# Filler matmuls on the tensor engine around the router, expert-indexing and final-sum phases

A Trainium2 kernel in raw Bass, reviewed for correctness before it was run.

## The reference

~~~python
import jax, jax.numpy as jnp
from jax import lax
import numpy as np
D_MODEL = 1024
BATCH = 1
SEQ = 512
DEPTH = 1
DEC_BATCH = 8
DEC_SEQ = 4
PAST_LEN = 4096
PAGE_SIZE = 128
D_RNN = D_MODEL
N_LRU_BLOCKS = 16
LRU_BLOCK = D_RNN // N_LRU_BLOCKS
LRU_CONV_W = 4
LRU_C = 8.0
D_CONV = D_MODEL
CONF_CONV_W = 31
N_EXPERTS = 16
N_GROUPS = 4
EXPERTS_PER_GROUP = N_EXPERTS // N_GROUPS
TOP_K = 2
D_EXPERT = D_MODEL // 2
N_IN = 2 * D_RNN + 2 * D_CONV + 2 * D_MODEL
SPLITS = [D_RNN, 2 * D_RNN, 2 * D_RNN + D_CONV, 2 * D_RNN + 2 * D_CONV, 2 * D_RNN + 2 * D_CONV + D_MODEL]
RMS_EPS = 1e-6
LN_EPS = 1e-5
kernel_name = 'hawk_conformer_moe_adaln_step'
def rmsnorm(x, g):
    xf = x.astype(jnp.float32)
    y = xf * lax.rsqrt(jnp.mean(xf * xf, axis=-1, keepdims=True) + RMS_EPS)
    return (y * g.astype(jnp.float32)).astype(x.dtype)
def layernorm(x, g, b):
    xf = x.astype(jnp.float32)
    mu = jnp.mean(xf, axis=-1, keepdims=True)
    xc = xf - mu
    var = jnp.mean(xc * xc, axis=-1, keepdims=True)
    y = xc * lax.rsqrt(var + LN_EPS) * g.astype(jnp.float32) + b.astype(jnp.float32)
    return y.astype(x.dtype)
def causal_dwconv(u, buf, w, b):
    width = w.shape[0]
    full = jnp.concatenate([buf.astype(u.dtype), u], axis=1)
    y = lax.conv_general_dilated(full, w[:, None, :].astype(u.dtype), window_strides=(1,),
                                 padding='VALID', dimension_numbers=('NWC', 'WIO', 'NWC'),
                                 feature_group_count=u.shape[-1])
    return y + b.astype(u.dtype), full[:, -(width - 1):]
def rg_lru(x, h0, start, wa, ba, wx, bx, lam):
    bsz, t_len, ch = x.shape
    f32 = jnp.float32
    xf = x.astype(f32)
    xb = xf.reshape(bsz, t_len, N_LRU_BLOCKS, LRU_BLOCK)
    r = jax.nn.sigmoid(jnp.einsum('bthi,hij->bthj', xb, wa.astype(f32)).reshape(bsz, t_len, ch) + ba.astype(f32))
    i = jax.nn.sigmoid(jnp.einsum('bthi,hij->bthj', xb, wx.astype(f32)).reshape(bsz, t_len, ch) + bx.astype(f32))
    log_a = -LRU_C * r * jax.nn.softplus(-lam.astype(f32))
    a = jnp.exp(log_a)
    mult = jnp.sqrt(-jnp.expm1(2.0 * log_a))
    reset = ((start + jnp.arange(t_len)) == 0)[None, :, None]
    a = jnp.where(reset, 0.0, a)
    mult = jnp.where(reset, 1.0, mult)
    bterm = mult * i * xf
    bterm = bterm.at[:, 0].add(a[:, 0] * h0.astype(f32))
    def comb(left, right):
        a1, b1 = left
        a2, b2 = right
        return a1 * a2, a2 * b1 + b2
    _, h = lax.associative_scan(comb, (a, bterm), axis=1)
    return h.astype(x.dtype), h[:, -1]
def moe(h, w_router, b_router, w_gate, w_up, w_down):
    bsz, t_len, d = h.shape
    hf = h.reshape(bsz * t_len, d)
    logits = hf.astype(jnp.float32) @ w_router.astype(jnp.float32) + b_router.astype(jnp.float32)
    probs = jax.nn.softmax(logits, axis=-1)
    grp_top, _ = lax.top_k(probs.reshape(-1, N_GROUPS, EXPERTS_PER_GROUP), TOP_K)
    grp = jnp.argmax(grp_top.sum(-1), axis=-1)
    in_grp = (jnp.arange(N_EXPERTS) // EXPERTS_PER_GROUP)[None, :] == grp[:, None]
    vals, idx = lax.top_k(jnp.where(in_grp, probs, -1.0), TOP_K)
    wts = vals / jnp.sum(vals, axis=-1, keepdims=True)
    combine = jnp.sum(jax.nn.one_hot(idx, N_EXPERTS, dtype=jnp.float32) * wts[..., None], axis=1)
    out = jnp.zeros(hf.shape, jnp.float32)
    for e in range(N_EXPERTS):
        ye = (jax.nn.silu(hf @ w_gate[e]) * (hf @ w_up[e])) @ w_down[e]
        out = out + combine[:, e:e + 1] * ye.astype(jnp.float32)
    return out.astype(h.dtype).reshape(bsz, t_len, d)
def layer(x, c, start, h0, lru_buf, conf_buf, w_ada, b_ada, g_mix, g_ffn, w_in, b_in,
          lru_conv_w, lru_conv_b, lru_wa, lru_ba, lru_wx, lru_bx, lru_lambda, w_lru_o,
          conf_conv_w, conf_conv_b, conf_ln_g, conf_ln_b, w_conf_o, w_out,
          w_router, b_router, w_gate, w_up, w_down):
    mod = jax.nn.silu(c) @ w_ada + b_ada
    sh1, sc1, gt1, sh2, sc2, gt2 = jnp.split(mod[:, None, :], 6, axis=-1)
    hm = rmsnorm(x, g_mix) * (1.0 + sc1) + sh1
    proj = hm @ w_in + b_in
    u_lru, gate_lru, conf_a, conf_b, bg_lru, bg_conf = jnp.split(proj, SPLITS, axis=-1)
    xc, new_lru_buf = causal_dwconv(u_lru, lru_buf, lru_conv_w, lru_conv_b)
    hseq, h_last = rg_lru(xc, h0, start, lru_wa, lru_ba, lru_wx, lru_bx, lru_lambda)
    out_a = (hseq * jax.nn.gelu(gate_lru)) @ w_lru_o
    glu = conf_a * jax.nn.sigmoid(conf_b)
    dc, new_conf_buf = causal_dwconv(glu, conf_buf, conf_conv_w, conf_conv_b)
    out_b = jax.nn.silu(layernorm(dc, conf_ln_g, conf_ln_b)) @ w_conf_o
    merged = jax.nn.sigmoid(bg_lru) * out_a + jax.nn.sigmoid(bg_conf) * out_b
    x = x + gt1 * (merged @ w_out)
    hf = rmsnorm(x, g_ffn) * (1.0 + sc2) + sh2
    x = x + gt2 * moe(hf, w_router, b_router, w_gate, w_up, w_down)
    return x, h_last, new_lru_buf, new_conf_buf
def setup_inputs(seed: int = 0) -> dict:
    key = jax.random.key(seed)
    ks = jax.random.split(key, 40)
    f32 = jnp.float32
    nrm = lambda k, s, sc: jax.random.normal(k, s, f32) * sc
    a0 = jax.random.uniform(ks[20], (DEPTH, D_RNN), f32, 0.9, 0.999)
    s = a0 ** (1.0 / LRU_C)
    lam = jnp.log(s) - jnp.log1p(-s)
    return {
        'x_prompt': nrm(ks[0], (BATCH, SEQ, D_MODEL), 1.0),
        'x_sample': nrm(ks[1], (DEC_BATCH, DEC_SEQ, D_MODEL), 1.0),
        'state_lru_h': nrm(ks[2], (DEPTH, DEC_BATCH, D_RNN), 0.5),
        'state_lru_conv': nrm(ks[3], (DEPTH, DEC_BATCH, LRU_CONV_W - 1, D_RNN), 1.0),
        'state_conf_conv': nrm(ks[4], (DEPTH, DEC_BATCH, CONF_CONV_W - 1, D_CONV), 1.0),
        'c_prompt': nrm(ks[5], (BATCH, D_MODEL), 1.0),
        'c_sample': nrm(ks[6], (DEC_BATCH, D_MODEL), 1.0),
        'w_ada': nrm(ks[7], (DEPTH, D_MODEL, 6 * D_MODEL), 0.5 * D_MODEL ** -0.5),
        'b_ada': nrm(ks[8], (DEPTH, 6 * D_MODEL), 0.02),
        'g_mix': 1.0 + nrm(ks[9], (DEPTH, D_MODEL), 0.05),
        'g_ffn': 1.0 + nrm(ks[10], (DEPTH, D_MODEL), 0.05),
        'w_in': nrm(ks[11], (DEPTH, D_MODEL, N_IN), D_MODEL ** -0.5),
        'b_in': nrm(ks[12], (DEPTH, N_IN), 0.02),
        'lru_conv_w': nrm(ks[13], (DEPTH, LRU_CONV_W, D_RNN), LRU_CONV_W ** -0.5),
        'lru_conv_b': nrm(ks[14], (DEPTH, D_RNN), 0.02),
        'lru_wa': nrm(ks[15], (DEPTH, N_LRU_BLOCKS, LRU_BLOCK, LRU_BLOCK), LRU_BLOCK ** -0.5),
        'lru_ba': nrm(ks[16], (DEPTH, D_RNN), 0.02),
        'lru_wx': nrm(ks[17], (DEPTH, N_LRU_BLOCKS, LRU_BLOCK, LRU_BLOCK), LRU_BLOCK ** -0.5),
        'lru_bx': nrm(ks[18], (DEPTH, D_RNN), 0.02),
        'lru_lambda': lam,
        'w_lru_o': nrm(ks[19], (DEPTH, D_RNN, D_MODEL), D_RNN ** -0.5),
        'conf_conv_w': nrm(ks[21], (DEPTH, CONF_CONV_W, D_CONV), CONF_CONV_W ** -0.5),
        'conf_conv_b': nrm(ks[22], (DEPTH, D_CONV), 0.02),
        'conf_ln_g': 1.0 + nrm(ks[23], (DEPTH, D_CONV), 0.05),
        'conf_ln_b': nrm(ks[24], (DEPTH, D_CONV), 0.02),
        'w_conf_o': nrm(ks[25], (DEPTH, D_CONV, D_MODEL), D_CONV ** -0.5),
        'w_out': nrm(ks[26], (DEPTH, D_MODEL, D_MODEL), D_MODEL ** -0.5),
        'w_router': nrm(ks[27], (D_MODEL, N_EXPERTS), D_MODEL ** -0.5),
        'b_router': nrm(ks[28], (N_EXPERTS,), 0.01),
        'w_gate': nrm(ks[29], (DEPTH, N_EXPERTS, D_MODEL, D_EXPERT), D_MODEL ** -0.5),
        'w_up': nrm(ks[30], (DEPTH, N_EXPERTS, D_MODEL, D_EXPERT), D_MODEL ** -0.5),
        'w_down': nrm(ks[31], (DEPTH, N_EXPERTS, D_EXPERT, D_MODEL), D_EXPERT ** -0.5),
        'g_final': 1.0 + nrm(ks[32], (D_MODEL,), 0.05),
    }
def reference(x_prompt, x_sample, state_lru_h, state_lru_conv, state_conf_conv, c_prompt, c_sample,
              w_ada, b_ada, g_mix, g_ffn, w_in, b_in, lru_conv_w, lru_conv_b, lru_wa, lru_ba,
              lru_wx, lru_bx, lru_lambda, w_lru_o, conf_conv_w, conf_conv_b, conf_ln_g, conf_ln_b,
              w_conf_o, w_out, w_router, b_router, w_gate, w_up, w_down, g_final):
    xp, xs = x_prompt, x_sample
    hp_list, lcp_list, ccp_list = [], [], []
    hs_list, lcs_list, ccs_list = [], [], []
    for l in range(DEPTH):
        lw = (w_ada[l], b_ada[l], g_mix[l], g_ffn[l], w_in[l], b_in[l], lru_conv_w[l], lru_conv_b[l],
              lru_wa[l], lru_ba[l], lru_wx[l], lru_bx[l], lru_lambda[l], w_lru_o[l],
              conf_conv_w[l], conf_conv_b[l], conf_ln_g[l], conf_ln_b[l], w_conf_o[l], w_out[l],
              w_router, b_router, w_gate[l], w_up[l], w_down[l])
        h0p = jnp.zeros((BATCH, D_RNN), jnp.float32)
        lbp = jnp.zeros((BATCH, LRU_CONV_W - 1, D_RNN), xp.dtype)
        cbp = jnp.zeros((BATCH, CONF_CONV_W - 1, D_CONV), xp.dtype)
        xp, hp, lcp, ccp = layer(xp, c_prompt, 0, h0p, lbp, cbp, *lw)
        xs, hs, lcs, ccs = layer(xs, c_sample, PAST_LEN, state_lru_h[l], state_lru_conv[l],
                                 state_conf_conv[l], *lw)
        hp_list.append(hp); lcp_list.append(lcp); ccp_list.append(ccp)
        hs_list.append(hs); lcs_list.append(lcs); ccs_list.append(ccs)
    y_prompt = rmsnorm(xp, g_final)
    y_sample = rmsnorm(xs, g_final)
    return (y_prompt, y_sample,
            jnp.stack(hp_list), jnp.stack(lcp_list), jnp.stack(ccp_list),
            jnp.stack(hs_list), jnp.stack(lcs_list), jnp.stack(ccs_list))
_drawn_inputs = setup_inputs
def setup_inputs(seed=0):
    import zlib
    import numpy as np
    out = dict(_drawn_inputs(seed))
    spreads = {}
    factors = {'lru_ba': 8.0, 'lru_bx': 6.71, 'conf_conv_b': 6.421, 'conf_ln_b': 8.0}
    for name, (base, spread) in spreads.items():
        noise = np.random.default_rng([zlib.crc32(name.encode()), seed]).standard_normal(out[name].shape)
        drawn = base * np.exp(spread * noise) if base else spread * noise
        out[name] = __import__('jax').numpy.asarray(drawn.astype(out[name].dtype))
    for name, factor in factors.items():
        out[name] = (out[name] * factor).astype(out[name].dtype)
    return out
~~~

## The kernel before

This version passed the check below.

Parts that the change does not touch are left out, as marked.

~~~python
from contextlib import ExitStack
import concourse.bass as bass
from concourse import mybir
F32 = mybir.dt.float32
F32R = mybir.dt.float32r
BF16 = mybir.dt.bfloat16
I32 = mybir.dt.int32
ALU = mybir.AluOpType
ACT = mybir.ActivationFunctionType
AX = mybir.AxisListType.X
P = 128
D = 1024
KC = D // P
TP = 512
NS, TS = 8, 4
TSAMP = NS * TS
T = TP + TSAMP
HALF = T // 2
NSEQ = 1 + NS
TILES = [P, P, P, P, TSAMP]
NT = len(TILES)
GC = 4
GW = GC * P
CT = 32
W3, W30 = 3, 30
NE, NG, EG = 16, 4, 4
DE = D // 2
CAP = P
MORE = (T - 1) // P
AHEAD = 3
EMPTY = 8
RAWS, SLOTS = 4, 4
XGS = 3
UNIT = 2 * D
MAX_OVER = 2 * T * 4 // (4 * P + 1)
RMS_EPS, LN_EPS = 1e-6, 1e-5
assert MORE == 4
R_LCONV, R_H0, R_CW, R_LW = 0, 24, 32, 63
R_CB, R_LNG, R_LNB, R_BA, R_BX, R_LAM, R_GMIX, R_LB, R_BIN = 67, 68, 69, 70, 71, 72, 73, 74, 75
R_BSH, R_BSC, R_C = 81, 82, 83
NVEC = 92
G_U, G_GATE, G_CA, G_CB, G_BL, G_BC = 0, 2, 4, 6, 8, 10
# ... lines 43 to 47 left out
def build(nc, a):
# ... lines 49 to 54 left out
    HW = GW // 2
    PIECE = KC * HW
    with ExitStack() as ctx:
        def sb(name, shape, dt=F32):
            return ctx.enter_context(nc.sbuf_tensor(name, shape, dt))
        def sem(name):
            return ctx.enter_context(nc.semaphore(name))
        with ExitStack() as under:
            under.enter_context(nc.sbuf_tensor("raw_place", [P, 2 * PIECE], F32))
            w_hi = under.enter_context(nc.sbuf_tensor("w_hi", [P, 2, KC, HW], F32R))
            w_lo = under.enter_context(nc.sbuf_tensor("w_lo", [P, 2, KC, HW], F32R))
        with ExitStack() as under:
            under.enter_context(nc.sbuf_tensor("unit_raw_place", [P, RAWS * UNIT], F32))
            slot_a = under.enter_context(nc.sbuf_tensor("slot_a", [P, 2, UNIT], F32R))
        ring_a = sb("ring_a", [P, 6 * PIECE])
        with ExitStack() as under:
            z_hi = under.enter_context(nc.sbuf_tensor("z_hi", [P, KC, T], F32R))
        with ExitStack() as under:
            slot_c = under.enter_context(nc.sbuf_tensor("slot_c", [P, SLOTS - 1, 2, UNIT], F32R))
        region_c = sb("region_c", [P, 13080])
        with ExitStack() as under:
            hm_hi = under.enter_context(nc.sbuf_tensor("hm_hi", [P, KC, T], F32R))
            z_lo = under.enter_context(nc.sbuf_tensor("z_lo", [P, KC, T], F32R))
        with ExitStack() as under:
            under.enter_context(nc.sbuf_tensor("x1_place", [P, 4352 + NT * D], F32))
            xgt_lo = under.enter_context(nc.sbuf_tensor("xgt_lo", [P, KC, P], F32R))
            hot = under.enter_context(nc.sbuf_tensor("hot", [P, T], F32R))
        region_b = sb("region_b", [P, 12288])
        with ExitStack() as under:
            hm_lo = under.enter_context(nc.sbuf_tensor("hm_lo", [P, KC, T], F32R))
        with ExitStack() as under:
            under.enter_context(nc.sbuf_tensor("xg_place", [P, 2 * D], F32))
            xgt_hi = under.enter_context(nc.sbuf_tensor("xgt_hi", [P, KC, P], F32R))
            under.enter_context(nc.sbuf_tensor("act_place", [P, DE], F32))
            act_hi = under.enter_context(nc.sbuf_tensor("act_hi", [P, DE // P, P], F32R))
            under.enter_context(nc.sbuf_tensor("yb_place", [P, 4 * D], F32))
            act_lo = under.enter_context(nc.sbuf_tensor("act_lo", [P, DE // P, P], F32R))
# ... lines 92 to 104 left out
        CH = 4 * GW
# ... lines 106 to 165 left out
        tri = sb("tri", [P, P], BF16)
        ones_b = sb("ones_b", [P, P], BF16)
        rt = sb("rt", [P, KC, NVEC])
        sct = sb("sct", [P, KC, CT])
# ... lines 170 to 191 left out
        ps = ctx.enter_context(nc.psum_tensor("ps", [P, 8, 512], F32))
        mod_scr = nc.dram_tensor("mod_scr", (NSEQ, 6 * D), F32, kind="Internal").ap()
        hf_scr = nc.dram_tensor("hf_scr", (T, D), F32, kind="Internal").ap()
        acc_scr = nc.dram_tensor("acc_scr", (T + CAP, D), F32, kind="Internal").ap()
# ... lines 196 to 438 left out
        LAST_DMAS = (1 + NS) + (1 + NS)
# ... lines 440 to 595 left out
        def _(pool):
# ... lines 597 to 603 left out
            g.affine_select(out=tri[:, :], in_=tri[:, :], compare_op=ALU.is_ge, fill=1.0,
                            base=0, pattern=[[-1, P]], channel_multiplier=1).then_inc(consts, 1)
            g.memset(ones_b[:, :], 1.0)
            g.memset(ones[:, :], 1.0).then_inc(consts, 1)
            g.memset(sct[:, :, :], 0.0).then_inc(zeroed, 1)
# ... lines 609 to 1001 left out
        def _(pe):
            mm, tr = nc.tensor.matmul, nc.tensor.transpose
            pe.wait_ge(consts, 3)
            def ada(b_, k, w):
                for j in range(4):
                    ins = mm(ps[CT * j:CT * (j + 1), b_, :], sct[:, k, :], w[:, j * GW:(j + 1) * GW],
                             start=(k == 0), stop=(k == KC - 1))
                ins.then_inc(ada_k, 1)
            def ada_strips(b):
# ... lines 1011 to 1013 left out
                for k in range(KC):
                    for j in range(4):
                        ins = mm(ps[CT * j:CT * (j + 1), 6, 0:P], sct[:, k, :],
                                 ada_w[b][j // 2][:, k, (j % 2) * P:(j % 2 + 1) * P], start=(k == 0), stop=(k == KC - 1))
                    ins.then_inc(ada_k, 1)
# ... lines 1019 to 1037 left out
            def first_part(n, k0, k1):
                kind, g, m = work[n]
                q = split_no[piece_of[(kind, g, m // 2)]]
                pe.wait_ge(w_lo_ok, q + 1)
                for k in range(k0, k1):
                    pe.wait_ge(hm_lo_ok, k + 1)
                    for w, xs in ((w_hi, (hm_hi, hm_lo)), (w_lo, (hm_hi,))):
                        for x in xs:
                            for h in range(2):
                                ins = mm(ps[:, bank(n) + h, 0:HALF], w[:, q % 2, k, (m % 2) * P:(m % 2 + 1) * P],
                                         x[:, k, h * HALF:(h + 1) * HALF], start=(k == 0 and w is w_hi and x is hm_hi),
                                         stop=(k == KC - 1 and w is w_lo))
                if k1 == KC:
                    ins.then_inc(pairs, 1)
            for t in range(4):
                x_turn(t)
            pe.wait_ge(sct_ok, 1)
            ada_strips(0)
            x_turn(4)
            ada_turn(0)
            ada_strips(1)
            first_part(0, 0, 1)
            ada_turn(1)
            first_part(0, 1, 2)
            first_part(1, 0, 2)
            ada_strips(2)
            first_part(0, 2, 3)
            ada_turn(2)
            first_part(0, 3, 4)
            first_part(1, 2, 4)
            first_part(0, 4, 6)
            first_part(1, 4, 6)
            ada_strips(3)
            ada_turn(3)
            first_part(2, 0, 6)
            for n in range(3):
                first_part(n, 6, 8)
            def chunk(n, w, m, rhs):
                for k in range(KC):
                    pe.wait_ge(sn_ok, k + 1)
                    for h in range(2):
                        ins = mm(ps[:, bank(n) + h, 0:HALF], w[:, k, m * P:(m + 1) * P],
                                 rhs[:, k, h * HALF:(h + 1) * HALF], start=(k == 0), stop=(k == KC - 1))
                return ins
            def chunk_split(n, q, m, x_hi, x_lo):
                for k in range(KC):
                    if x_hi is z_hi and k % GC == 0:
                        pe.wait_ge(z_lo_ok, k // GC + 1)
                    for w, xs in ((w_hi, (x_hi, x_lo)), (w_lo, (x_hi,))):
                        for x in xs:
                            for h in range(2):
                                ins = mm(ps[:, bank(n) + h, 0:HALF], w[:, q % 2, k, m * P:(m + 1) * P],
                                         x[:, k, h * HALF:(h + 1) * HALF], start=(k == 0 and w is w_hi and x is x_hi),
                                         stop=(k == KC - 1 and w is w_lo))
                return ins
            def rows_out(src, cols0, n, done):
                for k in range(KC):
                    ins = tr(ps[0:n, 4 + k // 4, (k % 4) * P:(k % 4 + 1) * P], src[:, k, cols0:cols0 + n], ident[:, :])
                ins.then_inc(last_tr, 1)
            for n, (kind, g, m) in enumerate(work):
                if n < 3:
                    continue
                if kind in ("in", "co", "lo"):
                    f = piece_of[(kind, g, m // 2)]
                    if f in split_no:
                        pe.wait_ge(w_lo_ok, split_no[f] + 1)
                    else:
                        pe.wait_ge(raw_full[f % 2], 16 * (f // 2 + 1))
                    drained(pe, n - 2)
                    if kind == "in":
                        ins = chunk_split(n, split_no[f], m % 2, hm_hi, hm_lo)
                    elif kind == "lo":
                        ins = chunk_split(n, split_no[f], m % 2, z_hi, z_lo)
                    else:
                        ins = chunk(n, raw[f % 2], m % 2, dc)
                    ins.then_inc(pairs, 1)
                elif kind in ("r", "i"):
                    drained(pe, n - 2)
                    pe.wait_ge(xc_ok, g * GC + m + 1)
                    for h in range(2):
                        ins = mm(ps[:, bank(n) + h, 0:HALF], gate_w[kind == "i"][:, g * GC + m, :],
                                 xc[:, m, h * HALF:(h + 1) * HALF], start=True, stop=True)
                    ins.then_inc(pairs, 1)
                elif kind == "mean":
                    drained(pe, n - 2)
                    pe.wait_ge(dc_summed, KC - 1)
                    for h in range(2):
                        ins = mm(ps[:, bank(n) + h, 0:HALF], ones[:, :], dc_sum[:, h * HALF:(h + 1) * HALF],
                                 start=True, stop=True)
                    ins.then_inc(pairs, 1)
                    rows_out(glu, TP, 62, 0)
                elif kind == "var":
                    drained(pe, n - 2)
                    for k in range(KC):
                        pe.wait_ge(sq_ok, k + 1)
                        for h in range(2):
                            ins = mm(ps[:, bank(n) + h, 0:HALF], ones[:, :], ln_sq[:, k, h * HALF:(h + 1) * HALF],
                                     start=(k == 0), stop=(k == KC - 1))
                    ins.then_inc(pairs, 1)
                    pe.wait_ge(last_sb, 1)
                    rows_out(u, TP, 35, 1)
                if (kind, g, m) == ("in", G_U, GC - 1):
                    pe.wait_ge(bd_in, 16 * 6)
                if n in ada_after:
                    if n == 3:
                        drained(pe, 2)
                    ada_next(ada_after[n])
                if (kind, g, m) == ("lo", 0, 0):
                    pe.wait_ge(last_sb, 2)
                    rows_out(hlast, 0, 33, 2)
            drained(pe, len(work) - 1)
            drained(pe, len(work) - 2)
            pe.wait_ge(merged_ok, KC)
            def w_out_samples():
                pe.wait_ge(x1_half, 2 * NT - 5)
                for k in range(KC):
                    for j in range(4):
                        ins = mm(ps[TSAMP * j:TSAMP * (j + 1), 0, 0:2 * P], merged[:, k, TP:], wo[j // 2]
                                 [:, k, (j % 2) * 2 * P:(j % 2 + 1) * 2 * P], start=(k == 0), stop=(k == KC - 1))
                ins.then_inc(out_ps, 2)
            def w_out(t):
                if t == NT - 1:
                    w_out_samples()
                    return
                n = TILES[t]
                for h in range(2):
                    pe.wait_ge(wo_full[h], 16)
                    j = 2 * t + h
                    if j >= 4:
                        pe.wait_ge(x1_half, j - 3)
                    for k in range(KC):
                        ins = mm(ps[0:n, j % 4, :], merged[:, k, t * P:t * P + n], wo[h][:, k, :],
                                 start=(k == 0), stop=(k == KC - 1))
                    ins.then_inc(out_ps, 1)
            def hf_turn(t):
                n = TILES[t]
                pe.wait_ge(hf_sum, t + 1)
                if t:
                    pe.wait_ge(hft_act, t)
                    pe.wait_ge(hft_dve, t)
                for k in range(KC):
                    ins = tr(ps[:, 4 + k // 4, (k % 4) * P:(k % 4) * P + n], hf[0:n, t % 2, k * P:(k + 1) * P],
                             ident[0:n, 0:n])
                ins.then_inc(hft_tr, 1)
            def logits(t):
                n = TILES[t]
                pe.wait_ge(hft_act, t + 1)
                pe.wait_ge(hft_dve, t + 1)
                for k in range(KC):
                    ins = mm(ps[0:n, 6, t * NE:(t + 1) * NE], hft[:, t % 2, k, 0:n], wr[:, k, :],
                             start=(k == 0), stop=(k == KC - 1))
                ins.then_inc(lg_ps, 1)
            for t in range(NT):
                w_out(t)
                if t == 0:
                    pe.wait_ge(last_sb, 3)
                if t >= 2:
                    logits(t - 2)
                if t:
                    hf_turn(t - 1)
            logits(NT - 2)
            hf_turn(NT - 1)
            logits(NT - 1)
            pe.wait_ge(sel_ok, 1)
            for t in range(NT + 1):
                for q in range(min(t, NT - 1) + 1):
                    last = q == min(t, NT - 1)
                    w = tri if last and t < NT else ones_b
                    ins = mm(ps[:, 7, t * NE:(t + 1) * NE], w[:, :], sel_b[:, q, :], start=(q == 0), stop=last)
            ins.then_inc(rank_ps, 1)
            def index(e, s):
                pe.wait_ge(mb_ok, e + 1)
                if e:
                    pe.wait_ge(w_slot_ok, e)
                c = 2 if e == 0 else 5
                for t in range(NT):
                    ins = mm(ps[:, 7, 256:256 + c], mb[:, s, t, :], tok6[:, t, e, 0:c], start=(t == 0), stop=(t == NT - 1))
                ins.then_inc(idx_ps, 1)
            def weigh_first():
                pe.wait_ge(idx_cp, 1)
                pe.wait_ge(wt_ok, 1)
                for t in range(NT):
                    ins = mm(ps[:, 7, 258:261], mb[:, 0, t, :], tok6[:, t, 0, 2:5], start=(t == 0), stop=(t == NT - 1))
                ins.then_inc(wt_ps, 1)
            pe.wait_ge(tok_ok, 1)
            index(0, 0)
            weigh_first()
            index(1, 1)
            index(2, 0)
            def xg_turn(e):
                pe.wait_ge(xg_full[e % XGS], 16 * (e // XGS + 1))
                for k in range(KC):
                    ins = tr(ps[:, 2 + k // 4, (k % 4) * P:(k % 4 + 1) * P], xg[e % XGS][:, k * P:(k + 1) * P], ident[:, :])
                ins.then_inc(xgt_ps, 1)
            def gate_up(e):
                pe.wait_ge(xgt_act, e + 1)
                pe.wait_ge(xgt_dve, e + 1)
                for b, kind in enumerate(("gate", "up")):
                    for c in range(2):
                        n = unit_no[(kind, e, c)]
                        pe.wait_ge(unit_lo, n + 1)
                        w_h = hi_slot(n).rearrange("p (k n) -> p k n", k=4)
                        w_l = lo_slot(n).rearrange("p (k n) -> p k n", k=4)
                        for k in range(4):
                            for x, w in ((xgt_hi, w_h), (xgt_lo, w_h), (xgt_hi, w_l)):
                                ins = mm(ps[:, b, :], x[:, 4 * c + k, :], w[:, k, :],
                                         start=(c == 0 and k == 0 and x is xgt_hi and w is w_h),
                                         stop=(c == 1 and k == 3 and w is w_l))
                        ins.then_inc(unit_used, 1)
            def h_turn(e):
                pe.wait_ge(h_ok, e + 1)
                for k in range(DE // P):
                    ins = tr(ps[:, 4, k * P:(k + 1) * P], act_g[:, k * P:(k + 1) * P], ident[:, :])
                ins.then_inc(ht_ps, 1)
            def down(e):
                pe.wait_ge(ht_lo_ok, e + 1)
                if e:
                    pe.wait_ge(y_act, e)
                for c in range(2):
                    n = unit_no[("down", e, c)]
                    pe.wait_ge(unit_lo, n + 1)
                    w_h = hi_slot(n).rearrange("p (k n) -> p k n", k=2)
                    w_l = lo_slot(n).rearrange("p (k n) -> p k n", k=2)
                    for k in range(2):
                        for x, w in ((act_hi, w_h), (act_lo, w_h), (act_hi, w_l)):
                            for h in range(2):
                                ins = mm(ps[:, 5 + h, :], x[:, 2 * c + k, :], w[:, k, h * DE:(h + 1) * DE],
                                         start=(c == 0 and k == 0 and x is act_hi and w is w_h),
                                         stop=(c == 1 and k == 1 and w is w_l))
                    ins.then_inc(unit_used, 1)
            xg_turn(0)
            for e in range(NE):
                gate_up(e)
                if e < NE - 1:
                    xg_turn(e + 1)
                if e + AHEAD < NE:
                    index(e + AHEAD, (e + AHEAD) % 2)
                if e:
                    down(e - 1)
                h_turn(e)
            down(NE - 1)
            pe.wait_ge(ov_ok, 1)
            n_over = pe.value_load(ovt[0:1, MAX_OVER:MAX_OVER + 1], min_val=0, max_val=MAX_OVER)
            with pe.If(n_over > 0):
                with pe.Fori(0, n_over) as k:
                    pe.wait_ge(mb_ok, k + NE + 1)
                    for t in range(NT):
                        ins = mm(ps[:, 7, 0:5], mb[:, 0, t, :], tok_ov[:, t, 0:5], start=(t == 0), stop=(t == NT - 1))
                    ins.then_inc(ov_pe, 1)
                    pe.wait_ge(ov_x, k * 16 + 16)
                    for c in range(KC):
                        ins = tr(ps[:, 2 + c // 4, (c % 4) * P:(c % 4 + 1) * P], xg[0][:, c * P:(c + 1) * P], ident[:, :])
                    ins.then_inc(ov_pe, 1)
                    pe.wait_ge(ov_dve, k * 4 + 1)
                    pe.wait_ge(ov_w, k * 48 + 48)
                    for w, b in ((wg, 0), (wu, 1)):
                        for c in range(KC):
                            ins = mm(ps[:, b, :], xgt[:, c, :], w[:, c, :], start=(c == 0), stop=(c == KC - 1))
                    ins.then_inc(ov_pe, 1)
                    pe.wait_ge(ov_dve, k * 4 + 2)
                    for c in range(DE // P):
                        ins = tr(ps[:, 4, c * P:(c + 1) * P], act_g[:, c * P:(c + 1) * P], ident[:, :])
                    ins.then_inc(ov_pe, 1)
                    pe.wait_ge(ov_dve, k * 4 + 3)
                    for c in range(DE // P):
                        for h in range(2):
                            ins = mm(ps[:, 5 + h, :], act_t[:, c, :], wd[:, c, h * DE:(h + 1) * DE],
                                     start=(c == 0), stop=(c == DE // P - 1))
                    ins.then_inc(ov_pe, 1)
            with pe.Else():
                pe.nop()
            def sums_before(t):
                n, banks = TILES[t], sum_banks(t)[0]
                pe.wait_ge(rows_in[t], 32)
                if t == 2:
                    pe.wait_ge(row_lo_ok, 1)
                if t >= 3:
                    pe.wait_ge(fin_dve, t - 2)
                for h in range(2):
                    mm(ps[0:n, banks[h], :], ident[0:n, 0:n], ya[0:n, t, h * 512:(h + 1) * 512], start=True, stop=False)
            def last_expert(t):
                n, banks = TILES[t], sum_banks(t)[0]
                pe.wait_ge(hot_ok, 1)
                pe.wait_ge(y_act, NE)
                for h in range(2):
                    mm(ps[0:n, banks[h], :], hot[:, t * P:t * P + n], row_hi[:, h * 512:(h + 1) * 512],
                       start=False, stop=False)
                pe.wait_ge(row_lo_ok, 1)
                for h in range(2):
                    ins = mm(ps[0:n, banks[h], :], hot[:, t * P:t * P + n], row_lo[:, h * 512:(h + 1) * 512],
                             start=False, stop=True)
                ins.then_inc(sum_ps, 1)
            for t in range(NT):
                sums_before(t)
                last_expert(t)
        @block.vector
        def _(dve):
            v = nc.vector
            ch = Chain(dve, dve_step)
            v.memset(ssq[:, :], 1.0).then_inc(ssq_clear, 1)
            dve.wait_ge(ssq_ok, NT)
            v.tensor_scalar(ssq[:, :], ssq[:, :], 1.0 / D, RMS_EPS, ALU.mult, ALU.add).then_inc(rms_ask, 1)
            dve.wait_ge(rms_sqrt, 1)
            def newton(n, lo, hi):
                r, q, w = rstd[0:n, lo:hi], nt1[0:n, lo:hi], ssq[0:n, lo:hi]
                ch.link(v.reciprocal(r, q))
                ch.link(v.tensor_tensor(q, r, r, ALU.mult))
                ch.link(v.scalar_tensor_tensor(q, q, -0.5, w, ALU.mult, ALU.mult))
                return v.scalar_tensor_tensor(r, q, 1.5, r, ALU.add, ALU.mult)
            newton(P, 0, NT).then_inc(rstd_ok, 1)
            dve.wait_ge(rstd_ok, 1)
            for t in range(NT):
                n = TILES[t]
                v.tensor_scalar(xt[0:n, t, :], xt[0:n, t, :], rstd[0:n, t:t + 1], None, ALU.mult).then_inc(xn_dve, 1)
            for t in (1, 3):
                dve.wait_ge(x_tr, t + 1)
                v.tensor_copy(hm[:, :, t * P:(t + 1) * P], ps[:, x_bank(t):x_bank(t) + 2, :]
                              .rearrange("p b (k c) -> p (b k) c", c=P)).then_inc(xt_dve, 1)
            def mod_finish(r):
                dve.wait_ge(ada_k, ada_done + KC * r)
                dve.wait_ge(bias_in[r], 16 * 4)
                v.tensor_tensor(mod_r[r], ps[:, (0, 4, 6)[r], :], bias_t[r], ALU.add).then_inc(ada_ok, 1)
            def per_step(x):
                return x.unsqueeze(3).to_broadcast([P, x.shape[1], NS, TS])
            def hm_scale(k):
                v.tensor_scalar(hm[:, k, 0:TP], hm[:, k, 0:TP], amod[:, k, 0:1], modt[:, k, 0:1], ALU.mult, ALU.add)\
                 .then_inc(hm_even, 1)
            def hm_second(k):
                dve.wait_ge(hm_hi_ok, k + 1)
                v.tensor_tensor(hm_lo[:, k, :], hm[:, k, :], hm_hi[:, k, :].bitcast(F32), ALU.subtract)\
                 .then_inc(hm_lo_ok, 1)
            def modulation(b):
                dve.wait_ge(ada_k, KC * (b + 1))
                v.tensor_copy(strips, ps[:, 6, 0:P]).then_inc(strips_ok, 1)
                ks = slice(2 * b, 2 * b + 2)
                def row(x):
                    return rt[:, ks, x:x + 1].to_broadcast([P, 2, NSEQ])
                dve.wait_ge(modt_tr, b + 1)
                turned = ps[:, 7, 0:P].rearrange("p (j s) -> p j s", s=CT)
                ch.do(v.tensor_tensor(modt[:, ks, :], turned[:, 0:2, 0:NSEQ], row(R_BSH), ALU.add))
                ch.link(v.scalar_tensor_tensor(amul[:, :, :], turned[:, 2:4, 0:NSEQ], 1.0, row(R_BSC), ALU.add, ALU.add))
                v.tensor_tensor(amod[:, ks, :], amul[:, :, :], row(R_GMIX), ALU.mult).then_inc(modt_ok, 1)
            dve.wait_ge(params_in, 16)
            for b in range(4):
                modulation(b)
                dve.wait_ge(modt_ok, b + 1)
                if b == 0:
                    dve.wait_ge(xt_act, 3)
                    dve.wait_ge(xt_dve, 2)
                ks = slice(2 * b, 2 * b + 2)
                samples = hm[:, ks, TP:].rearrange("p k (s t) -> p k s t", s=NS)
                ch.do(v.tensor_tensor(samples, samples, per_step(amod[:, ks, 1:]), ALU.mult))
                hm_scale(2 * b)
                ch.wait()
                v.tensor_tensor(samples, samples, per_step(modt[:, ks, 1:]), ALU.add).then_inc(samples_ok, 1)
                for k in (2 * b, 2 * b + 1):
                    hm_second(k)
            lam = rt[:, :, R_LAM]
            ch.link(v.tensor_scalar(spt[:, 0, :], lam, -1.0, None, ALU.mult))
            v.tensor_tensor(spt[:, 0, :], spt[:, 0, :], lam, ALU.max).then_inc(sp_ask, 1)
            ch.link(v.tensor_copy(spt[:, 3, :], lam))
            dve.wait_ge(sp_exp, 1)
            e_, y_, y2, acc = spt[:, 1, :], spt[:, 0, :], spt[:, 2, :], sp4[:, :]
            ch.link(v.tensor_scalar(y2, e_, 2.0, None, ALU.add))
            ch.link(v.reciprocal(y2, y2))
            ch.link(v.tensor_tensor(y_, e_, y2, ALU.mult))
            ch.link(v.tensor_tensor(y2, y_, y_, ALU.mult))
            ch.link(v.tensor_scalar(acc, y2, 1.0 / 17, 1.0 / 15, ALU.mult, ALU.add))
            for c in (13, 11, 9, 7, 5, 3, 1):
                ch.link(v.tensor_tensor(acc, acc, y2, ALU.mult))
                ch.link(v.tensor_scalar(acc, acc, 1.0 / c, None, ALU.add))
            ch.link(v.tensor_tensor(acc, acc, y_, ALU.mult))
            ch.link(v.tensor_scalar(e_, spt[:, 3, :], -1.0, 0.0, ALU.mult, ALU.max))
            ch.link(v.scalar_tensor_tensor(acc, acc, 2.0, e_, ALU.mult, ALU.add))
            v.tensor_scalar(acc, acc, 4.0, None, ALU.mult).then_inc(sp_ok, 1)
            def conformer(k):
                dve.wait_ge(conv_ok, k + 1)
                acc = (dc[:, k, 0:TP], odd[k])
                if k == 0:
                    ch.do(v.tensor_scalar(acc[0], glu[:, k, 0:TP], rt[:, k, R_CW:R_CW + 1], rt[:, k, R_CB:R_CB + 1],
                                          ALU.mult, ALU.add))
                if k in (0, KC - 1):
                    ch.do(v.tensor_scalar(acc[1], glu[:, k, 1:1 + TP], rt[:, k, R_CW + 1:R_CW + 2], None, ALU.mult))
                if k:
                    dve.wait_ge(tap_ok, k)
                sums = (ps[:, 5, 0:TP], ps[:, 7, 0:TP])
                for j in range(2, 31):
                    ch.wait_but_one()
                    ch.do(v.scalar_tensor_tensor(acc[0] if j == 30 else sums[j % 2], glu[:, k, j:j + TP],
                                                 rt[:, k, R_CW + j:R_CW + j + 1],
                                                 acc[j % 2] if j < 4 else sums[j % 2], ALU.mult, ALU.add))
                ch.wait()
                ch.do(v.tensor_tensor(acc[0], acc[0], sums[1], ALU.add))
                dve.wait_ge(prod_ok, k + 1)
                out = dc[:, k, TP:].rearrange("p (s t) -> p t s", s=NS)
                v.tensor_reduce(out, prod, AX, ALU.add).then_inc(prod_used, 1)
                dve.wait_ge(prod_used, k + 1)
                v.tensor_scalar(dc[:, k, TP:], dc[:, k, TP:], rt[:, k, R_CB:R_CB + 1], None, ALU.add).then_inc(dc_ok, 1)
            def lru_conv(k):
                m = k % GC
                n = place[("in", G_U + k // GC, k % GC)]
                dve.wait_ge(pair_act, sum(by_act[:n + 1]))
                dve.wait_ge(us_ok, KC + 1)
                ch.do(v.tensor_copy(u_s[:, k, :, W3:], seqs(u[:, k, W3 + TP:])))
                acc, acs = xc[:, m, 0:TP], seqs(xc[:, m, TP:])
                ch.link(v.tensor_scalar(acc, u[:, k, 0:TP], rt[:, k, R_LW:R_LW + 1], rt[:, k, R_LB:R_LB + 1],
                                        ALU.mult, ALU.add))
                ch.link(v.tensor_scalar(acs, u_s[:, k, :, 0:TS], rt[:, k, R_LW:R_LW + 1], rt[:, k, R_LB:R_LB + 1],
                                        ALU.mult, ALU.add))
                for j in range(1, 4):
                    w = rt[:, k, R_LW + j:R_LW + j + 1]
                    ch.do(v.scalar_tensor_tensor(acc, u[:, k, j:j + TP], w, acc, ALU.mult, ALU.add))
                    ins = v.scalar_tensor_tensor(acs, u_s[:, k, :, j:j + TS], w, acs, ALU.mult, ALU.add)
                    if j < 3:
                        ch.link(ins)
                ins.then_inc(xc_ok, 1)
            def lru_1(g):
                last = place[("i", g, GC - 1)]
                dve.wait_ge(pair_act, sum(by_act[:last + 1]))
                ch.do(v.tensor_tensor(ii, ii, xc, ALU.mult))
                dve.wait_ge(t_ok, g + 1)
                ch.link(v.tensor_scalar(rec, tt, 1.0, None, ALU.add))
                ch.link(v.reciprocal(rec[:, 0:2], rec[:, 0:2]))
            def lru_1b(g):
                v.reciprocal(rec[:, 2:GC], rec[:, 2:GC]).then_inc(t_copied, 1)
                dve.wait_ge(t_copied, g + 1)
            def lru_2(g):
                ch.link(v.tensor_copy(hst[:, 0, 0:GC], ii[:, :, 0]))
                dve.wait_ge(sqrt_ok, g + 1)
                ch.link(v.scalar_tensor_tensor(tt, tt, 2.0, rec, ALU.mult, ALU.mult))
                ch.link(v.tensor_tensor(ii, ii, tt, ALU.mult))
            def lru_3(g):
                ch.do(v.tensor_scalar(rec, rec, 2.0, -1.0, ALU.mult, ALU.add))
                ch.link(v.tensor_copy(ii[:, :, 0], hst[:, 0, 0:GC]))
                for m in range(GC):
                    ch.do(v.tensor_tensor_scan(xc[:, m, 0:TP], rec[:, m, 0:TP], ii[:, m, 0:TP], 0.0, ALU.mult, ALU.add))
            def lru_4(g):
                def step(x, s):
                    return x[:, :, TP:].rearrange("p m (s t) -> p m s t", s=NS)[:, :, :, s]
                prev = rt[:, g * GC:(g + 1) * GC, R_H0:R_H0 + NS]
                for s in range(TS):
                    ch.link(v.tensor_tensor(step(xc, s), step(rec, s), prev, ALU.mult))
                    ch.link(v.tensor_tensor(step(xc, s), step(xc, s), step(ii, s), ALU.add))
                    prev = step(xc, s)
                ch.do(v.tensor_copy(hlast[:, g * GC:(g + 1) * GC, :], xc[:, :, TP - 1:]))
                gate = place[("in", G_GATE + g, GC - 1)]
                dve.wait_ge(pair_act, sum(by_act[:gate + 1]))
                zz = z[:, g * GC:(g + 1) * GC, :]
                v.tensor_tensor(zz, zz, xc, ALU.mult).then_inc(z_ok, 1)
            def last_rows(i, n, bank_rows):
                dve.wait_ge(last_tr, i + 1)
                dst = (last_glu, last_u, last_h)[i]
                if i == 2:
# ... lines 1491 to 1844 left out
_ROWS = ['state_lru_conv', 'state_lru_h', 'conf_conv_w', 'lru_conv_w', 'conf_conv_b', 'conf_ln_g', 'conf_ln_b',
         'lru_ba', 'lru_bx', 'lru_lambda', 'g_mix', 'lru_conv_b', 'b_in']
_INS = ['x_prompt', 'x_sample', 'state_conf_conv', 'w_ada', 'b_ada', 'g_ffn', 'w_in', 'lru_wa', 'lru_wx', 'w_lru_o', 'w_conf_o', 'w_out', 'w_router', 'b_router', 'w_gate', 'w_up', 'w_down', 'g_final']
_OUTS = [('yp', (1, 512, 1024)), ('ys', (8, 4, 1024)), ('hp', (1, 1, 1024)), ('lcp', (1, 1, 3, 1024)),
         ('ccp', (1, 1, 30, 1024)), ('hs', (1, 8, 1024)), ('lcs', (1, 8, 3, 1024)), ('ccs', (1, 8, 30, 1024))]
def kernel(**inputs):
# ... lines 1851 to 1855 left out
    for name in _INS:
        x = _np.ascontiguousarray(inputs[name])
        arrays[f"in_{name}"] = x
        aps[name] = nc.dram_tensor(f"in_{name}", x.shape, mybir.dt.from_np(x.dtype), kind="ExternalInput").ap()
    for name, shape in _OUTS:
        aps[name] = nc.dram_tensor(f"out_{name}", shape, F32, kind="ExternalOutput").ap()
    def feed(name, x):
        arrays[f"in_{name}"] = x = _np.ascontiguousarray(x)
        aps[name] = nc.dram_tensor(f"in_{name}", x.shape, mybir.dt.from_np(x.dtype), kind="ExternalInput").ap()
# ... lines 1865 to 1874 left out
~~~

## The change

The tensor engine idles while other engines do softmax, expert selection, ranking, index building and the token gather, and idle time drops its clock to half rate. The change adds `keep_busy(count)`, which issues throw-away bf16 matmuls of `ones_b` by `ones_b` into 128 otherwise unused columns of PSUM bank 7. Calls with tuned counts sit at the waits between the router logits and the first expert, and before the final sums. The expert and sum matmuls should then start on a warm array, with no result changed.

~~~diff
--- before.py
+++ after.py
@@ -1194,11 +1194,17 @@
                 if t >= 2:
                     logits(t - 2)
                 if t:
                     hf_turn(t - 1)
+            def keep_busy(count):
+                for _ in range(count):
+                    mm(ps[:, 7, 384:512], ones_b[:, :], ones_b[:, :], start=True, stop=True)
+            keep_busy(32)
             logits(NT - 2)
+            keep_busy(16)
             hf_turn(NT - 1)
             logits(NT - 1)
+            keep_busy(56)
             pe.wait_ge(sel_ok, 1)
             for t in range(NT + 1):
                 for q in range(min(t, NT - 1) + 1):
                     last = q == min(t, NT - 1)
@@ -1219,9 +1225,11 @@
                 for t in range(NT):
                     ins = mm(ps[:, 7, 258:261], mb[:, 0, t, :], tok6[:, t, 0, 2:5], start=(t == 0), stop=(t == NT - 1))
                 ins.then_inc(wt_ps, 1)
             pe.wait_ge(tok_ok, 1)
+            keep_busy(20)
             index(0, 0)
+            keep_busy(48)
             weigh_first()
             index(1, 1)
             index(2, 0)
             def xg_turn(e):
@@ -1265,8 +1273,9 @@
                                          start=(c == 0 and k == 0 and x is act_hi and w is w_h),
                                          stop=(c == 1 and k == 1 and w is w_l))
                     ins.then_inc(unit_used, 1)
             xg_turn(0)
+            keep_busy(32)
             for e in range(NE):
                 gate_up(e)
                 if e < NE - 1:
                     xg_turn(e + 1)
@@ -1326,8 +1335,9 @@
                 for h in range(2):
                     ins = mm(ps[0:n, banks[h], :], hot[:, t * P:t * P + n], row_lo[:, h * 512:(h + 1) * 512],
                              start=False, stop=True)
                 ins.then_inc(sum_ps, 1)
+            keep_busy(24)
             for t in range(NT):
                 sums_before(t)
                 last_expert(t)
         @block.vector
~~~

## The check

The check is the build for the chip, then a run in the instruction-level simulator with its race detector on. The run must end, and the outputs must be finite and agree with the reference within bounds. The ways it can end:

A. it passes
B. a data race: two accesses to the same memory (SBUF, PSUM or DRAM) that nothing orders, a PSUM bank conflict among them
C. a semaphore race: a wait that different increments can meet, or an increment or clear that is not ordered with a wait and can change what the wait sees
D. deadlock or hang: instructions wait on each other for ever, whether the build finds the cycle, the simulator stops, or the run times out
E. NaN or inf turns up in an output or on the way
F. wrong values: finite, but they differ from the reference by more than the check allows
G. a read of memory that was never written or still holds another tile's data, or an access out of bounds
H. the build refuses the kernel: no space, an operand or instruction that the hardware rules do not allow, or a check of the builder such as low-precision accumulation
I. the chip stops the program with an error

## The review, before the run

The diff adds one writer, the tensor engine, to `ps[:, 7, 384:512]` at seven call sites. It adds no wait and no increment. Nothing reads those columns after the router begins, so the bytes are safe. The real question is who else uses bank 7 on the same partitions, because a PSUM collision is judged by bank and quadrant, not by column (the Trainium skill, "PSUM — Partial Sum Buffer"). Each filler writes all 128 partitions, hence all four quadrants.

**Fillers around the logits (32, 16, 56).** Earlier bank 7 users are `turned = ps[:, 7, 0:P]` in `modulation` and `sums` in `conformer`. Both finish before `pe.wait_ge(merged_ok, KC)`. Logits use bank 6, `hf_turn` banks 4 and 5, `w_out` banks 0 to 3. These look safe.

**keep_busy(20) after `tok_ok`.** The rank matmuls have just filled `ps[:, 7, 0:96]` and raised `rank_ps`. Another engine must read those ranks from bank 7 to build `mb`. Before the change, the next bank 7 write came in `index(0, 0)`, behind `pe.wait_ge(mb_ok, e + 1)`. The filler runs ahead of that wait, guarded by `tok_ok` alone. The code that raises `tok_ok` is not shown. If it does not follow the rank read, this already collides.

**keep_busy(48) between `index(0, 0)` and `weigh_first()`.** This place deserves the least trust.
- `index(0, 0)` writes `ps[:, 7, 256:258]` and raises `idx_ps`.
- Another engine then copies those two columns out and raises `idx_cp`.
- `weigh_first` opens with `pe.wait_ge(idx_cp, 1)` before writing columns 258:261. Those columns are disjoint from 256:258, so this wait protects the bank rather than the bytes.
- The 48 fillers are issued before that wait. Nothing orders them against the copy; they start as soon as `idx_ps` is raised.
- At N=128 a matmul takes about 56 ns warm and 107 ns cold, so the run lasts about 2.7 to 5.1 µs. The copy is on the critical path and should fall inside that window.

This is a tensor-engine write and another engine's read, same bank, same quadrants, unordered.

**keep_busy(32) after `xg_turn(0)`.** `index(2, 0)` has just raised `idx_ps` a third time. Its reader of `ps[:, 7, 256:261]` reports through `w_slot_ok`, which the tensor engine does not await at 3 before the filler. `xg_full[0]` concerns only expert 0. This pair is unordered too.

**keep_busy(24) before the final sums.** The last indexing results are consumed before `down(NE - 1)`. In the overflow loop, the `ov_dve` waits follow the index read. `sum_banks` is not shown, but the sums come later on the same engine. Probably safe.

**Accumulation bits.** `start=True` clears written bits across bank 7 but leaves the data. No other bank 7 group is open at any call: rank, index and weigh groups each begin and end without a filler inside. Values already written remain readable, as the rank groups themselves show.

**Operands.** `ones_b` is [128, 128] bf16, set by `g.memset(ones_b[:, :], 1.0)` ahead of the memset that raises `consts`, and the tensor engine waits for `consts` 3. The output is fp32, 512 bytes wide and inside one bank. `mm` is in scope. No build objection.

**Semaphores and deadlock.** The fillers neither wait nor increment, so all counts stand and no cycle appears.

**Numerics.** Each filler writes finite 128.0 values that nobody reads. Wrong values could come only from the collision itself.

The bank guard already written into `weigh_first` is the strongest evidence: the filler steps around it.

A 0.17, B 0.76, C 0.01, D 0.01, E 0.01, F 0.01, G 0.01, H 0.01, I 0.01

Forecast: B.

## The result

The version failed with a data race.

~~~text
PsumBankConflict: PSUM bank conflict (core 0): DVE READ(ps) and the earlier PE WRITE(ps) both use PSUM bank 7, partitions 0-31, and nothing orders them: the earlier instruction is PE instruction #3446 and engine DVE is only synchronized with PE instructions through #3426. Two engines may not access one 2048-byte PSUM bank within the same 32-partition quadrant at the same time, reads included and whether or not their bytes overlap (here partitions 0-127 on PE and 0-127 on DVE): the bank is one single-ported RAM per partition and the hardware does not arbitrate. On trn2 the NEFF runs to completion and NRT reports TRAINIUM_NC_ERROR_TYPE_PSUM_COLLISION (NRT_EXEC_COMPLETED_WITH_ERR, code 1004), a colliding read can return corrupted data and a colliding Activation or DVE write is mostly dropped; measured for every pairing of a PE write, an Activation read or write and a DVE read or write in one block, clean across quadrants and across banks. Order the two with a semaphore wait, or put them on different banks. (neuron-cc's scheduler fences such pairs, in a pass concourse does not run; Tile serializes the accesses to each PSUM bank.)
Prior Instruction I-5712 :  PE Matmult out=[dt.float32@ps_set+3968:[[4096, 128], [1, 128]]] in=[dt.bfloat16@ones_b_set:[[128, 128], [1, 128]], dt.bfloat16@ones_b_set:[[128, 128], [1, 128]]] start_tensor_calc=True stop_tensor_calc=True tile_size=(128, 128) tile_position=(0, 0) 
Current Instruction I-8773 : DVE TensorTensor wait:S[rank_ps]>=1 out=[dt.float32@region_b_set+2288:[[12288, 128], [1, 80]]] in=[dt.float32@ps_set+3584:[[4096, 128], [1, 80]], dt.float32@region_b_set+2788:[[12288, 128], [1, 80]]] op=AluOpType.mult  update:S[dve_step]++1
~~~

## The repair

A later version passed the same check. Against the failing version:

~~~diff
--- before.py
+++ after.py
@@ -1189,27 +1189,25 @@
                 ins.then_inc(lg_ps, 1)
             for t in range(NT):
                 w_out(t)
                 if t == 0:
                     pe.wait_ge(last_sb, 3)
                 if t >= 2:
                     logits(t - 2)
                 if t:
                     hf_turn(t - 1)
-            def keep_busy(count):
+            def keep_busy(b, count):
                 for _ in range(count):
-                    mm(ps[:, 7, 384:512], ones_b[:, :], ones_b[:, :], start=True, stop=True)
-            keep_busy(32)
+                    mm(ps[:, b, 0:P], ones_b[:, :], ones_b[:, :], start=True, stop=True)
             logits(NT - 2)
-            keep_busy(16)
             hf_turn(NT - 1)
             logits(NT - 1)
-            keep_busy(56)
+            keep_busy(1, 56)
             pe.wait_ge(sel_ok, 1)
             for t in range(NT + 1):
                 for q in range(min(t, NT - 1) + 1):
                     last = q == min(t, NT - 1)
                     w = tri if last and t < NT else ones_b
                     ins = mm(ps[:, 7, t * NE:(t + 1) * NE], w[:, :], sel_b[:, q, :], start=(q == 0), stop=last)
             ins.then_inc(rank_ps, 1)
             def index(e, s):
                 pe.wait_ge(mb_ok, e + 1)
@@ -1220,21 +1218,21 @@
                     ins = mm(ps[:, 7, 256:256 + c], mb[:, s, t, :], tok6[:, t, e, 0:c], start=(t == 0), stop=(t == NT - 1))
                 ins.then_inc(idx_ps, 1)
             def weigh_first():
                 pe.wait_ge(idx_cp, 1)
                 pe.wait_ge(wt_ok, 1)
                 for t in range(NT):
                     ins = mm(ps[:, 7, 258:261], mb[:, 0, t, :], tok6[:, t, 0, 2:5], start=(t == 0), stop=(t == NT - 1))
                 ins.then_inc(wt_ps, 1)
             pe.wait_ge(tok_ok, 1)
-            keep_busy(20)
+            keep_busy(1, 20)
             index(0, 0)
-            keep_busy(48)
+            keep_busy(1, 48)
             weigh_first()
             index(1, 1)
             index(2, 0)
             def xg_turn(e):
                 pe.wait_ge(xg_full[e % XGS], 16 * (e // XGS + 1))
                 for k in range(KC):
                     ins = tr(ps[:, 2 + k // 4, (k % 4) * P:(k % 4 + 1) * P], xg[e % XGS][:, k * P:(k + 1) * P], ident[:, :])
                 ins.then_inc(xgt_ps, 1)
             def gate_up(e):
@@ -1268,19 +1266,19 @@
                     w_l = lo_slot(n).rearrange("p (k n) -> p k n", k=2)
                     for k in range(2):
                         for x, w in ((act_hi, w_h), (act_lo, w_h), (act_hi, w_l)):
                             for h in range(2):
                                 ins = mm(ps[:, 5 + h, :], x[:, 2 * c + k, :], w[:, k, h * DE:(h + 1) * DE],
                                          start=(c == 0 and k == 0 and x is act_hi and w is w_h),
                                          stop=(c == 1 and k == 1 and w is w_l))
                     ins.then_inc(unit_used, 1)
             xg_turn(0)
-            keep_busy(32)
+            keep_busy(1, 32)
             for e in range(NE):
                 gate_up(e)
                 if e < NE - 1:
                     xg_turn(e + 1)
                 if e + AHEAD < NE:
                     index(e + AHEAD, (e + AHEAD) % 2)
                 if e:
                     down(e - 1)
                 h_turn(e)
@@ -1330,19 +1328,19 @@
                 pe.wait_ge(y_act, NE)
                 for h in range(2):
                     mm(ps[0:n, banks[h], :], hot[:, t * P:t * P + n], row_hi[:, h * 512:(h + 1) * 512],
                        start=False, stop=False)
                 pe.wait_ge(row_lo_ok, 1)
                 for h in range(2):
                     ins = mm(ps[0:n, banks[h], :], hot[:, t * P:t * P + n], row_lo[:, h * 512:(h + 1) * 512],
                              start=False, stop=True)
                 ins.then_inc(sum_ps, 1)
-            keep_busy(24)
+            keep_busy(4, 24)
             for t in range(NT):
                 sums_before(t)
                 last_expert(t)
         @block.vector
         def _(dve):
             v = nc.vector
             ch = Chain(dve, dve_step)
             v.memset(ssq[:, :], 1.0).then_inc(ssq_clear, 1)
             dve.wait_ge(ssq_ok, NT)
~~~

## Why

**Where the two accesses are.** The message names a PE matmul writing `ps_set+3968` and a DVE `TensorTensor` reading 80 columns from `ps_set+3584`. Bank 7 starts at 7 × 512 = 3584. The write starts at column 384, which is the filler's `ps[:, 7, 384:512]` with `ones_b` for both operands. The read covers columns 0 to 79, which is NT × NE = 5 × 16 rank columns. The columns do not overlap, but the bank and all partitions are the same.

**Which filler it is.** The DVE read carries `wait:S[rank_ps]>=1`. That semaphore is raised by the last rank matmul through `ins.then_inc(rank_ps, 1)`, so the DVE is synchronized at least that far. The filler lies beyond that point, 3446 − 3426 = 20 instructions on. Next in code come `pe.wait_ge(tok_ok, 1)` and `keep_busy(20)`. A filler of `keep_busy(48)` would lie at least 26 on, behind 20 fillers and the five matmuls of `index(0, 0)`. The distance fits the twentieth filler of `keep_busy(20)` exactly, if #3426 is the last rank matmul and waits are not counted as instructions.

**Order of events.**
- The rank group ends and raises `rank_ps`, which releases the DVE read of bank 7.
- The tensor engine passes `tok_ok` and writes bank 7 again. The message says that nothing orders this write and the read, so `tok_ok` does not stand for the rank read being done.
- Before the change, the next bank 7 write was in `index(0, 0)`, behind `pe.wait_ge(mb_ok, e + 1)`. The filler was put ahead of that wait.

**What the repair does.** `keep_busy` takes a bank, and `keep_busy(1, 20)` writes bank 1. Rank and index results stay in bank 7, so filler and rank read no longer share a bank. This is a cure: the accesses may overlap freely.

By the shown lines the tensor engine has no other work in bank 1 at that point. Its last `w_out` write is j = 5 (t = 2, h = 1). The next user is `gate_up(0)`, on the same engine, and `xg_turn(0)` uses banks 2 and 3. That the read of j = 5 has ended seems to rest on the `hf_sum` and `hft` waits, whose producers are left out above. The passing run supports it.

**The other lines.**
- `keep_busy(1, 48)` and `keep_busy(1, 32)` take away the same hazard against readers of `ps[:, 7, 256:261]`. By the shown lines those sites were also unguarded, but the run reported only one conflict.
- `keep_busy(56)`, now `keep_busy(1, 56)`, did not cause this report: it precedes the rank group, which the DVE had already waited for. The same holds for the two deleted fillers, `keep_busy(32)` and `keep_busy(16)`.
- `keep_busy(4, 24)` comes long after the reported read. No run shows that bank 7 failed there.

**What is not settled.** The evidence does not show who raises `tok_ok`, whether the 48, 32 and 24 sites would have been reported in turn, or why two fillers were dropped rather than moved. Changing only the bank of the 20, 48 and 32 calls might be enough; not run.

## On a chip

Yes, if the two overlap in time. The Trainium skill's page "PSUM — Partial Sum Buffer" reports that a tensor-engine write and a VectorE read in one bank and quadrant raise `PSUM_COLLISION` (status 1004) even on disjoint columns, and that colliding reads mostly return wrong data. Here that data would be the ranks; no chip run of this kernel is shown.

## The review in hindsight

The letter was right, and the deciding step was to judge the filler by bank and quadrant, not by its unused columns, and then look for bank 7 readers still at work.

The reported site was not the one the review put first. The review gave least trust to `keep_busy(48)`, while the tool's report fits `keep_busy(20)`. The review had described that site correctly: "The filler runs ahead of that wait, guarded by `tok_ok` alone." It left the site conditional because the producer of `tok_ok` is left out above, which is fair.

The 48 site was the firmer suspect on the shown lines, since its fillers stand ahead of the `idx_cp` wait, but the 20 site was a suspect too. The rank group raises `rank_ps` just before it, and no printed wait between the two is known to report the rank read as done. It is also the earlier of the two in code order.

The other two suspected sites, 48 and 32, were neither confirmed nor cleared by the run. The repair moves both off bank 7.

## What to carry to other kernels

When dummy work that writes PSUM is added, look for a bank that no other engine reads or writes during that stretch, and check that it holds no open accumulation group and that the dummy output overwrites no result still to be read; unused columns of a busy bank do not prevent the bank conflict. For each insertion point, list the last producer in that bank, the semaphore that releases its reader, and the wait that shows the reader has finished. If the new write stands ahead of that last wait, touches the same quadrants, and nothing else orders it after the reader, it races, even though the existing code behind the wait was sound.
